# A change to a kernel

A Trainium2 kernel in raw Bass. Each change is traced through the code before it is run; then its result is given, and at the end why.

## The inputs

From the reference program:

~~~python
D_MODEL = 2048
BATCH = 1
SEQ = 256
DEPTH = 1
D_HGRN = D_MODEL // 2
HGRN_HEAD_DIM = 128
HGRN_HEADS = D_HGRN // HGRN_HEAD_DIM
D_CONV = D_MODEL - D_HGRN
D_MIX = D_HGRN + D_CONV
CONV_WIDTH = 3
CHUNK = 64
D_FF = -(-8 * D_MODEL // (3 * 256)) * 256
EPS = 1e-6
SPLIT_SIZES = (D_HGRN, D_HGRN, D_HGRN, D_HGRN, D_HGRN, D_CONV, D_CONV, D_CONV)
D_IN_PROJ = sum(SPLIT_SIZES)
SPLIT_OFFSETS = [int(o) for o in np.cumsum(SPLIT_SIZES)[:-1]]
N_HEADS_MLA = 8
Q_LORA_RANK = 512
KV_LORA_RANK = 512
QK_NOPE_DIM = 128
QK_ROPE_DIM = 64
QK_HEAD_DIM = QK_NOPE_DIM + QK_ROPE_DIM
V_HEAD_DIM = 128
MLA_WIDTH = N_HEADS_MLA * V_HEAD_DIM
N_HEADS_SB = 8
SB_HEAD_DIM = 128
SB_WIDTH = N_HEADS_SB * SB_HEAD_DIM
D_FF_2 = -(-8 * D_MODEL // (3 * 256)) * 256
D_IN = Q_LORA_RANK + KV_LORA_RANK + QK_ROPE_DIM + 3 * SB_WIDTH + 2 * D_MODEL
Q_BLOCK = 128
ROPE_THETA = 10000.0
_drawn_inputs = setup_inputs
def setup_inputs(seed=0):
    out = dict(first_inputs(seed))
    for name, value in second_inputs(seed + 1).items():
        if name != "x":
            out[name + "_2"] = value
    return out
def setup_inputs(seed=0):
    import zlib
    import numpy as np
    out = dict(_drawn_inputs(seed))
    spreads = {}
    factors = {'hgrn_norm_w': 6.934,
     'ffn_norm_w': 4.356,
     'final_norm_w': 2.677,
     'g_norm1_2': 7.138,
     'g_norm2_2': 4.209,
     'g_q_latent_2': 8.0,
     'g_kv_latent_2': 8.0,
     'g_q_head_2': 8.0,
     'g_k_head_2': 8.0}
    for name, (base, spread) in spreads.items():
        noise = np.random.default_rng([zlib.crc32(name.encode()), seed]).standard_normal(out[name].shape)
        drawn = base * np.exp(spread * noise) if base else spread * noise
        out[name] = __import__('jax').numpy.asarray(drawn.astype(out[name].dtype))
    for name, factor in factors.items():
        out[name] = (out[name] * factor).astype(out[name].dtype)
    return out
~~~

## The kernel

This version passes the check below. Parts that the changes do not touch are left out, as marked.

~~~python
from contextlib import ExitStack
from dataclasses import dataclass
import numpy as np
import concourse.bass as bass
from concourse import mybir
P = 128
S = 256
D = 2048
KT = D // P
EPS = 1e-6
BIG = -1.0e30
ALU = mybir.AluOpType
ACT = mybir.ActivationFunctionType
F32 = mybir.dt.float32
F32R = mybir.dt.float32r
I32 = mybir.dt.int32
AX_X = mybir.AxisListType.X
RAW = 4
HL = 4
AHEAD = HL - 1
NSTAT = 320
SKEW = 4
SPARE = 4
WARM = 14
LIFE = 14
KB = 1024
VEC_COLS = (
# ... lines 28 to 31 left out
VEC_AT = {}
NVEC = 0
# ... lines 34 to 36 left out
PARTS = ((0, 6), (6, 11))
ADA_BATCHES = (range(8), range(8, 16), range(16, 20), range(20, 24))
XT_AT = (0, 2, 4, 6, 8, 10, 12, 16)
# ... lines 40 to 51 left out
    def add(kind, arg, name, nb, groups, lhs, kts=None):
        kts = kts or [4 * g + i for g in groups for i in range(4)]
        blocks.append(Block(kind, arg, name, nb, tuple(groups), lhs, tuple(kts), len(blocks)))
    def ffn(f, w_gu, w_dn, lhs):
        for part, (f0, f1) in enumerate(PARTS):
            for j in range(f0, f1):
                add("fgate", (f, j), w_gu, j, range(4), lhs)
                add("fup", (f, j), w_gu, 11 + j, range(4), lhs)
            for j in range(4):
                add("fdown", (f, part, j), w_dn, j, range(f0, f1), "a", list(range(4 * (f1 - f0))))
    at = {"q": 0, "ff": 2, "fb": 4, "i": 6, "gate": 8, "b": 10, "c": 12, "h": 14}
    for g in range(2):
        for kind in ("q", "ff", "fb", "i", "gate", "c", "h", "b"):
# ... lines 65 to 95 left out
        self.at = {(b.kind,) + b.arg: b for b in self.blocks}
# ... lines 97 to 132 left out
    def start_of(self, *key):
        b = self.at[key]
        return next(c for c, ch in enumerate(self.chunks) if ch[0] is b and ch[1] == 0)
# ... lines 136 to 180 left out
    def end(self, *key):
        return self.last[self.at[key].index, 1] + 1
    def begin(self, *key):
        return self.first[self.at[key].index]
    def buffers(self):
        self.buf, self.after, ring = {}, {}, []
# ... lines 187 to 214 left out
    def unit_free(self, u):
        if u in self.ada_base:
            return self.ada_base[u] + 1
        return self.split_at[self.last_chunk[u]] + 1
class Dry:
    def __getattr__(self, name):
        def op(*args, **kwargs):
            return self
        return op
class Counts:
    def __init__(self, sem):
        self.sem, self.sems = sem, {}
        self.value, self.n = {}, {}
        self.bank, self.banks = {}, 0
        self.real = False
    def of(self, name):
        if name not in self.sems:
            self.sems[name] = self.sem("s_" + name)
        return self.sems[name]
    def ev(self, name, *key):
        self.n[name] = self.n.get(name, 0) + 1
        if not self.real:
            assert (name,) + key not in self.value, (name, key)
            self.value[(name,) + key] = self.n[name]
        return self.of(name), 1
    def on(self, name, *key):
        if not self.real:
            return self.of(name), 1
        return self.of(name), self.value[(name,) + key]
    def again(self):
        self.real, self.n, self.banks = True, {}, 0
def two_block_kernel(nc, a, out):
    ctx = ExitStack()
    with ctx:
        def sem(name):
            return ctx.enter_context(nc.semaphore(name))
        pl = Plan({n: v.shape[0] for n, v in a.items()})
        bk = Counts(sem)
        ev, on = bk.ev, bk.on
        top = [nc.sbuf_base + (-nc.sbuf_base) % 64]
        def nbytes(shape):
            return int(np.prod(shape[1:])) * 4
        def at(name, shape, dt, offset):
            assert offset + nbytes(shape) <= nc.sbuf_usable_end, (name, offset)
            return nc.alloc_sbuf_tensor_at(name, shape, dt, offset=offset)
        def take(n):
            o = top[0]
            top[0] += n + (-n) % 64
            return o
        def new(name, shape, dt=F32):
            return at(name, shape, dt, take(nbytes(shape)))
        raw = [new(f"raw{i}", [P, 4, 512]) for i in range(RAW)]
        whi = [new(f"whi{i}", [P, 2, 512], F32R) for i in range(HL)]
        wlo = [new(f"wlo{i}", [P, 2, 512], F32R) for i in range(HL)]
        x_at = take(16 * KB)
        x = at("x", [P, 2, D], F32, x_at)
        hH = new("hH", [P, KT, S], F32R)
        hL = new("hL", [P, KT, S], F32R)
        ident = new("ident", [P, P])
        ones_r = new("ones_r", [P, P], F32R)
        sel = new("sel", [P, P])
        vec = new("vec", [P, NVEC])
        grope = new("grope", [P, 2, 64])
        cosd = new("cosd", [P, 2, 64])
        sind = new("sind", [P, 2, 64])
        kpe = new("kpe", [P, 2, 64])
        stat = new("stat", [P, NSTAT])
        adaF = new("adaF", [P, 96])
        posi = new("posi", [P, 2], I32)
        freq = new("freq", [P, 32])
        T = [new(f"tmp{i}", [P, 512]) for i in range(7)]
        ada_at = take(4 * KB)
        AD = [at(f"adacc{i}", [P, 512], F32, ada_at + 2 * KB * i) for i in range(2)]
        arena = top[0]
        mix_at = top[0]
        mH = new("mH", [P, KT, S], F32R)
        mL = new("mL", [P, KT, S], F32R)
        xT = at("xT", [P, KT, S], F32, mix_at)
        Qx = at("Qx", [P, 2, 1024], F32, x_at)
        Kx = at("Kx", [P, 2, 1024], F32, x_at + 8 * KB)
        qT = new("qT", [P, 1024])
        TA = new("TA", [P, 2048])
        TB = new("TB", [P, 1024])
        ST = new("ST", [P, 2, 4, P])
        sx_at = top[0]
        SX = new("SX", [P, 2, 4, P])
        KC = at("KC", [P, 1024], F32, sx_at)
        Vv = new("Vv", [P, 2, 512])
        Gg = new("Gg", [P, 2, 512])
        U = new("U", [P, 4, S + 2])
        msk = new("msk", [P, 7, P], I32)
        top[0] = arena
        aH_at = top[0]
        aH = new("aH", [P, 24, S], F32R)
        aL_at = top[0]
        aL = new("aL", [P, 24, S], F32R)
        for i, kt in enumerate((20, 0, 4, 8)[:SPARE]):
            whi.append(at(f"xhi{i}", [P, 2, 512], F32R, aH_at + kt * KB))
            wlo.append(at(f"xlo{i}", [P, 2, 512], F32R, aL_at + kt * KB))
        fwB = new("fwB", [P, D])
        gtB = new("gtB", [P, D])
        gT = new("gT", [P, 32])
        grow = nc.dram_tensor("grow", (2, D), F32, kind="Internal").ap()
        AUX = [new("aux", [P, 512]), T[4]] + AD
        FT = new("turned", [P, 2, 512])
        across = nc.dram_tensor("across", (2, 2, P, 512), F32, kind="Internal").ap()
        top[0] = arena
        r1 = top[0]
        qn = new("qn", [P, 8, S])
        kn = new("kn", [P, 8, S])
        qr = new("qr", [P, 8, S])
        kr = new("kr", [P, 4, S])
        vm = new("vm", [P, 2, 1024])
        yaH = at("yaH", [P, 8, S], F32R, r1)
        yaL = at("yaL", [P, 8, S], F32R, r1 + 8 * KB)
        ybH = at("ybH", [P, 8, S], F32R, r1 + 16 * KB)
        ybL = at("ybL", [P, 8, S], F32R, r1 + 24 * KB)
        ya_at = top[0]
        ya = new("ya", [P, 8, S])
        r3 = top[0]
        qs = new("qs", [P, 8, S])
        ks = new("ks", [P, 8, S])
        vs = new("vs", [P, 2, 1024])
        amask = new("amask", [P, 2, 384])
        late_part = new("late_part", [P, P])
        NS = [at(f"square{m}", [P, 512], F32, ya_at + 2 * KB * m) for m in range(2)]
        gl_at = [r1 + 32 * KB, ya_at, ya_at + 4 * KB] + [r3 + 4 * KB * i for i in range(5)]
        gl = [at(f"gl{i}", [P, 2, 512], F32, o) for i, o in enumerate(gl_at)]
        cqH = at("cqH", [P, 4, S], F32R, r3)
        cqL = at("cqL", [P, 4, S], F32R, r3 + 4 * KB)
        ckH = at("ckH", [P, 4, S], F32R, r3 + 8 * KB)
        ckL = at("ckL", [P, 4, S], F32R, r3 + 12 * KB)
        banks = [ctx.enter_context(nc.psum_tensor(f"bank{i}", [P, 512], F32)) for i in range(8)]
        halves = {"h1": (hH, hL), "mix": (mH, mL), "h2": (hH, hL), "a": (aH, aL), "h3": (hH, hL),
                  "cq": (cqH, cqL), "ck": (ckH, ckL), "ya": (yaH, yaL), "yb": (ybH, ybL), "me": (hH, hL),
                  "h4": (hH, hL)}
        def visit(v):
            return sem_visit, v + 1
        def acc(b, m):
            return banks[2 * (b.index % 2) + m]
        def summed(b, m):
            return acc(b, m)[:, :].rearrange("p (a b) -> p b a", b=2)
        def plain(t):
            return t.rearrange("p (b a) -> p b a", b=2)
        def acc_free(b, m):
            return sem_acc[2 * (b.index % 2) + m], 1
        def acc_read(b, m):
            return sem_acc[2 * (b.index % 2) + m], pl.acc_n[b.index, m] + 1
        def next_bank(e, *key):
            n = bk.banks
            bk.banks += 1
            bk.bank[key] = n
            if n >= 4:
                e.wait_ge(sem_side[n % 4], n // 4)
            return banks[4 + n % 4]
        def side(*key):
            return banks[4 + bk.bank.get(key, 0) % 4]
        def side_free(*key):
            return sem_side[bk.bank.get(key, 0) % 4], 1
        def side_read(*key):
            n = bk.bank.get(key, 0) if not bk.real else bk.bank[key]
            return sem_side[n % 4], n // 4 + 1
        def raw_here(u):
            return sem_raw[u % RAW], 16 * (u // RAW + 1)
        sem_visit = bk.of("visit")
        sem_acc = [sem(f"s_acc{i}") for i in range(4)]
        sem_side = [sem(f"s_side{i}") for i in range(4)]
        sem_raw = [sem(f"s_raw{i}") for i in range(RAW)]
        sem_first = [sem(f"s_first{i}") for i in range(5)]
        sem_xT = [sem(f"s_xT{i}") for i in range(7)]
        sem_x1, sem_vec, sem_late, sem_pos = sem("s_x1"), sem("s_vec"), sem("s_late"), sem("s_pos")
        sem_row, sem_gt = sem("s_row"), sem("s_gt")
        sem_away, sem_back = sem("s_away"), sem("s_back")
        sem_ident, sem_fw, sem_am, sem_out = sem("s_ident"), sem("s_fw"), sem("s_am"), sem("s_out")
        def vc(name, i=0, n=1):
            return vec[:, VEC_AT[name] + i:VEC_AT[name] + i + n]
        stat_n = [0]
        def cols(n):
            b = stat_n[0]
            stat_n[0] += n
            assert stat_n[0] <= NSTAT
            return b
        def sc(b, n=1):
            return stat[:, b:b + n]
        b_half, b_warm = cols(16), cols(1)
        b_c, b_e, b_lb, b_om = cols(16), cols(16), cols(16), cols(16)
        b_quad, ssq, b_r1, b_r2 = cols(4), cols(8), cols(2), cols(2)
        b_o, b_s = [cols(8), cols(8)], [cols(8), cols(8)]
        b_ss, b_mm, b_r3, b_r34 = cols(16), cols(4), cols(2), cols(2)
        b_A1, b_A2, b_r5, b_pf = cols(16), cols(16), cols(2), cols(2)
        b_li, b_lr = [cols(2), cols(2)], [cols(2), cols(2)]
        b_kss, b_qss = cols(2), cols(16)
        b_nr = {"q": cols(16), "k": cols(16)}
        b_ni = {k: cols(8) for k in (("q", 0), ("q", 1), ("k", 0), ("k", 1))}
        b_mx = [cols(6) for _ in range(3)]
        b_rr = cols(2)
        def f(ap):
            return ap.bitcast(F32)
        def v4(t):
            return t[:, :].rearrange("p (a b) -> p a b", a=4)
        def v8(t):
            return t[:, :].rearrange("p (a b) -> p a b", a=8)
        def by_token(ap):
            return ap.rearrange("p k (i t) -> p i k t", t=32)
        def in_turn(m):
            return FT[:, m, :].rearrange("p (i k t) -> p i k t", i=4, k=4)
        def tok_half(t3, m):
            return t3.rearrange("p (a b) -> p a b", a=4)[:, :, P * m:P * m + P]
        def pair_ap(t, base, n, h):
            ap = t[:, :, :]
            return bass.AP(tensor=ap.tensor, offset=ap.offset + base,
                           ap=[list(ap.ap[0]), [2 * h, n // (2 * h)], [1024 + h, 2], [1, h]])
        def narrow(t, side_by_side, lo):
            if not side_by_side:
                return t.rearrange("p (k n) -> p k n", n=64)
            return t.rearrange("p a b -> p (a b)").rearrange("p (k h n) -> p k h n", h=2, n=64)[:, :, lo, :]
        SQ = T + AD[:1]
        def ev_tmp(b, m):
            return T[2 * (b.index % 2) + m]
        def ffn_tmp(j, m):
            return T[2 * (j % 2) + m]
        H0 = [pl.end("fb", g) + 6 for g in range(2)]
        SELECT = pl.begin("ff", 0) + 9
        ROPE0 = pl.begin("fgate", 1, 8) + 4
        QR0 = pl.end("uqr")
        MLA0 = pl.begin("heads", "qs", 0) + 6
        SPLIT0 = MLA0 + 3 * 7 + 8
        SB0 = pl.end("heads", "ks", 1) + 4
        GT0 = {2: pl.end("sb", 0) + 2, 5: pl.ada_done[23] + 2}
        SK = pl.skew
        SLOTS = len(pl.visits) + 4
        blocks = pl.blocks
        def live(s):
            for b in blocks:
                t = s - pl.last[b.index, 1] - 1
                if 0 <= t < LIFE:
                    yield b, t
        def late0(b):
            return 5 if b.index == 0 else 0
        ups = [b for b in blocks if b.kind == "fup" and b.arg[1] + 1 not in (PARTS[0][1], PARTS[1][1])]
        def sent(b):
            return sem_away, 32 * (ups.index(b) + 1)
        def landed(b):
            return sem_back, 64 * (ups.index(b) + 1)
        def hlev(u):
            lev = (u - 3) // 3 - 1
            return lev if u % 3 == 0 and -1 <= lev <= 6 else None
        EVT = ("q", "h", "b")
        def ada_part(js):
            i = ADA_BATCHES.index(js)
            whole = kpe[:, :, :].rearrange("p a b -> p (a b)") if i == 0 else late_part[:, :]
            return whole[:, 64 * (i == 3):64 * (i == 3) + 16 * len(js)]
        def tensor_program(e):
            def turn(o, i, n=P):
                return e.transpose(o, i, ident[0:n, 0:n])
            def turn_tokens(b, m, key):
                t, o = ev_tmp(b, m), next_bank(e, *key)
                for k in range(4):
                    ins = turn(o[:, P * k:P * k + P], t[:, P * k:P * k + P])
                ins.then_inc(*ev("pe_turn", *key))
            def turn_pair(src, k0, key):
                o = next_bank(e, *key)
                for i in range(2):
                    for m in range(2):
                        ins = turn(o[:, P * (2 * i + m):P * (2 * i + m) + P], src(m)[:, P * (k0 + i):P * (k0 + i) + P])
                ins.then_inc(*ev("pe_turn", *key))
            def block_side(b, t):
# ... lines 482 to 492 left out
                elif kind == "out" and t in (2, 3):
                    e.wait_ge(*on("dve_x1", b.index, 1))
                    turn_pair(lambda m: x[:, m, :], 4 * b.arg[0] + 2 * (t - 2), (b.index, t - 2))
                elif kind == "fup" and t == 2 and b not in ups:
                    f_, j = b.arg
                    for m in range(2):
                        e.wait_ge(*acc_read(b, m))
                        o = next_bank(e, b.index, m)
                        for k in range(4):
                            ins = turn(o[:, P * k:P * k + P], ffn_tmp(j, m)[:, P * k:P * k + P])
                        ins.then_inc(*ev("pe_turn", b.index, m))
                elif kind == "latent" and t == 4:
# ... lines 505 to 581 left out
            def mla_head(h, t):
                if t == 0:
                    if h == 0:
                        e.wait_ge(*side_read("rope", "k", 1))
                        e.wait_ge(*side_read("rope", "q", 1))
                    o = next_bank(e, "mla", h, "score")
                    for lo, hi, qa, ke in ((0, 128, 0, 128), (128, 384, 128, 256)):
                        e.matmul(o[:, lo:hi], qn[:, h, qa:qa + P], kn[:, h, 0:ke], start=True, stop=False)
                        ins = e.matmul(o[:, lo:hi], qr[:, h, qa:qa + P], kr[:, h // 2, 0:ke], start=False, stop=True)
                    ins.then_inc(*ev("pe_head", "mla", h, "score"))
                else:
                    values(h, vm, "mla", t, on("dve_head", "mla", h, "p"))
            def sb_head(h, t):
                if t == 0:
                    if h == 0:
                        e.wait_ge(*side_read(pl.at["heads", "ks", 1].index, 1))
                    o = next_bank(e, "sb", h, "score")
                    e.matmul(o[:, 0:P], qs[:, h, 0:P], ks[:, h, 0:P], start=True, stop=True)
                    e.matmul(o[:, P:384], qs[:, h, P:S], ks[:, h, :], start=True, stop=True).then_inc(
                        *ev("pe_head", "sb", h, "score"))
                else:
                    values(h, vs, "sb", t, on("dve_head", "sb", h, "p"))
# ... lines 604 to 641 left out
            def norm_first(w, m, p):
                y, c0 = T[2 * m + p // 2], S * (p % 2)
                if p < 2:
                    e.wait_ge(*on("dve_norm", w, m, "y0", p))
                elif p == 2:
                    e.wait_ge(*on("act_norm", w, m, "y1"))
                o = next_bank(e, "norm", w, m, p)
                turn(o[:, 0:P], y[:, c0:c0 + P])
                turn(o[:, P:S], y[:, c0 + P:c0 + S]).then_inc(*ev("pe_norm", w, m, p))
            def norm_rest(w, j, p):
                if p == 0:
                    e.wait_ge(*on("act_norm", w, j, "rest"))
                    e.wait_ge(*on("dve_norm", w, j, "rest"))
                o = next_bank(e, "norm", w, j, p)
                for i in range(2):
                    for m in range(2):
                        c0 = S * p + P * i
                        ins = turn(o[:, P * (2 * i + m):P * (2 * i + m) + P], T[2 * (j - 2) + m][:, c0:c0 + P])
                ins.then_inc(*ev("pe_norm", w, j, p))
            def amid(v):
                for w, v0 in enumerate(SK):
                    k = v - v0
                    if k == 7:
                        norm_first(w, 0, 2)
                        norm_first(w, 0, 3)
                    elif k in (11, 12):
                        norm_first(w, 1, 2 * (k - 11))
                        norm_first(w, 1, 2 * (k - 11) + 1)
                    elif 14 <= k <= 17:
                        norm_rest(w, 2 + (k - 14) // 2, (k - 14) % 2)
            def left_here(b, i, ci, m):
# ... lines 673 to 683 left out
                elif b.kind == "fdown" and b.arg[2] == 0 and i == 0 and kt % 4 == 0 and m == 0:
                    up = pl.at["fup", b.arg[0], PARTS[b.arg[1]][0] + kt // 4]
                    for m_ in range(2):
                        e.wait_ge(*(on("dve_aL", up.index, m_) if up in ups else side_read(up.index, m_)))
                elif (b.kind == "latent" and b.arg == (0,) or b.kind == "fgate" and b.arg == (2, 0)) and (
                        i == 0 or (kt, m) == (1, 1)):
# ... lines 690 to 705 left out
            def pairs(w, i):
                return w[:, i, :].rearrange("p (b a) -> p a b", b=2)
# ... lines 708 to 748 left out
        def scalar_program(e):
            def cast(c):
# ... lines 751 to 754 left out
                if c == 0:
                    for k in range(2):
                        e.wait_ge(sem_first[k], 16)
                        e.copy(whi[i][:, k:k + 1, :], raw[0][:, k:k + 1, :]).then_inc(*ev("act_hi", c, k))
                        feature(1 + k)
                    return
# ... lines 761 to 764 left out
                if b.kind == "kpe":
                    for k, w in enumerate((whi, wlo)):
                        e.copy(narrow(w[i][:, :, :], True, 0), narrow(raw[u % RAW][:, k, :], False, 0)).then_inc(
                            *ev("act_hi", c, k))
                    return
                e.copy(whi[i][:, :, :], raw[u % RAW][:, 2 * hf:2 * hf + 2, :]).then_inc(*ev("act_hi", c, 0))
            def feature(kt):
                if kt in XT_AT:
                    e.wait_ge(sem_xT[XT_AT.index(kt)], 16)
                e.activation(hH[:, kt, :], xT[:, kt, :], ACT.Copy, bias=0.0, scale=vc("attn_norm_w", kt)).then_inc(
                    *ev("act_h1", kt))
            def scaled_high(hi, key, k0, gname):
                o = side(*key)
                e.wait_ge(*on("pe_turn", *key))
                for i in range(2):
                    ins = e.activation(hi[:, k0 + i, :], o[:, S * i:S * i + S], ACT.Copy, bias=0.0, scale=vc(gname, k0 + i))
                ins.then_inc(*ev("act_half", *key))
            def block_side(b, t):
# ... lines 783 to 800 left out
                elif kind in ("q", "h") and t == 2:
                    for m in range(2):
                        e.wait_ge(*on("pe_turn", b.index, m))
                        d = tok_half(qT[:, :], m) if kind == "q" else U[:, :, 1 + P * m:1 + P * m + P]
                        e.copy(d, v4(side(b.index, m))).then_inc(*side_free(b.index, m))
                elif kind in ("ff", "fb") and t in (2, 3):
                    m, z = t - 2, int(kind == "ff")
# ... lines 808 to 812 left out
                elif kind == "b" and t == 3:
                    g = b.arg[0]
                    for m in range(2):
                        e.wait_ge(*side_read(b.index, m))
                        e.copy(mH[:, 8 + 4 * g:12 + 4 * g, P * m:P * m + P], v4(T[5 + m])).then_inc(
                            *ev("act_half", b.index, m))
                elif kind == "out" and t == 1:
                    j = b.arg[0]
                    for m in range(2):
                        e.wait_ge(*on("dve_x1", b.index, m))
                        e.activation(acc(b, m)[:, :], x[:, m, 512 * j:512 * j + 512], ACT.Square, bias=0.0, scale=1.0,
                                     accum_out=sc(ssq + 4 * m + j)).then_inc(*acc_free(b, m))
                elif kind == "out" and t in (2, 3):
                    scaled_high(hH, (b.index, t - 2), 4 * b.arg[0] + 2 * (t - 2), "ffn_norm_w")
                elif kind == "fgate" and t == 0:
                    f_, j = b.arg
                    e.wait_ge(*visit(end))
                    if b.arg == (1, 0):
                        e.wait_ge(*on("pool_pow", "r2"))
                    for m in range(2):
                        e.activation(plain(ffn_tmp(j, m)[:, :]), summed(b, m), ACT.Sigmoid, bias=0.0,
                                     scale=sc(b_r2 + m) if f_ == 1 else 1.0).then_inc(*ev("act_sig", b.index, m))
                elif kind == "fup" and t == 3 and b in ups:
                    for m in range(2):
                        e.wait_ge(*on("dve_turned", b.index, m))
                        for q in range(4):
                            for i in range(4):
                                ins = e.copy(FT[32 * q:32 * q + 32, m, P * i:P * i + P],
                                             ffn_tmp(b.arg[1], m)[32 * i:32 * i + 32, P * q:P * q + P])
                        ins.then_inc(*ev("act_moved", b.index, m))
                elif kind == "fup" and t == 11 and b in ups:
                    f_, j = b.arg
                    k0 = 4 * (j - PARTS[j >= 6][0])
                    for m in range(2):
                        e.wait_ge(*on("act_moved", b.index, m))
                        e.copy(by_token(aH[:, k0:k0 + 4, P * m:P * m + P]), in_turn(m)).then_inc(
                            *ev("act_half", b.index, m))
                elif kind == "fup" and t == 2 and b not in ups:
                    f_, j = b.arg
                    k0 = 4 * (j - PARTS[j >= 6][0])
                    for m in range(2):
                        e.wait_ge(*on("pe_turn", b.index, m))
                        e.copy(aH[:, k0:k0 + 4, P * m:P * m + P], v4(side(b.index, m))).then_inc(
                            *ev("act_half", b.index, m))
                elif kind == "fdown" and b.arg[:2] == (1, 1) and b.arg[2] < 3 and t == 1:
                    j = b.arg[2]
                    for m in range(2):
                        o = acc(b, m)[:, :]
                        e.wait_ge(*on("dve_fin", j, m, "s"))
                        e.activation(o, T[5 + m][:, :], ACT.Square, bias=0.0, scale=1.0, accum_out=sc(b_ss + 8 * m + j)).then_inc(
                            *ev("act_fin", j, m))
                        e.wait_ge(*on("dve_fin", j, m, "x"))
                        e.wait_ge(*on("act_fin", j, m))
                        e.activation(o, x[:, m, 512 * j:512 * j + 512], ACT.Square, bias=0.0, scale=1.0,
                                     accum_out=sc(b_ss + 8 * m + 4 + j)).then_inc(*acc_free(b, m))
                elif kind == "latent" and t == 0:
                    e.wait_ge(*visit(end))
                    for m in range(2):
                        e.copy(plain(ev_tmp(b, m)[:, :]), summed(b, m)).then_inc(*ev("act_evac", b.index, m))
                    for m in range(2):
                        e.wait_ge(*on("act_evac", b.index, m))
# ... lines 874 to 884 left out
                elif kind == "kpe" and t == 0:
                    e.wait_ge(*visit(end))
                    e.copy(ev_tmp(b, 0)[:, 0:S], acc(b, 0)[:, 0:S]).then_inc(*acc_free(b, 0))
                elif kind == "kpe" and t == 2:
                    e.wait_ge(*side_read(b.index))
# ... lines 890 to 893 left out
                elif kind in ("vs", "uv") and t == 0:
                    e.wait_ge(*visit(end))
                    d, n = (vs if kind == "vs" else vm), b.arg[0]
                    for m in range(2):
                        e.copy(plain(d[:, m, 512 * n:512 * n + 512]), summed(b, m)).then_inc(*acc_free(b, m))
                elif kind == "uqr" and t == 0:
                    e.wait_ge(*visit(end))
                    for m in range(2):
                        e.copy(plain(AD[m][:, :]), summed(b, m)).then_inc(*acc_free(b, m))
                elif kind == "uqr" and t == 1:
                    for m in range(2):
# ... lines 905 to 907 left out
                elif kind == "nope" and t == 0:
                    e.wait_ge(*visit(end))
                    for m in range(2):
                        e.copy(plain(ev_tmp(b, m)[:, :]), summed(b, m)).then_inc(*acc_free(b, m))
                elif kind == "nope" and t == 1:
                    for m in range(2):
# ... lines 914 to 926 left out
                elif kind == "heads" and t == 0:
                    e.wait_ge(*visit(end))
                    for m in range(2):
                        e.copy(plain(ev_tmp(b, m)[:, :]), summed(b, m)).then_inc(*acc_free(b, m))
                elif kind == "heads" and t == 2:
                    d, n = (qs if b.arg[0] == "qs" else ks), b.arg[1]
                    for m in range(2):
                        e.wait_ge(*on("pe_turn", b.index, m))
                        e.copy(d[:, 4 * n:4 * n + 4, P * m:P * m + P], v4(side(b.index, m))).then_inc(
                            *side_free(b.index, m))
                elif kind == "gl" and t == (3 if b.arg[0] == 3 else 0):
# ... lines 938 to 946 left out
                elif kind == "sb" and t in (2, 3):
                    m, j = t - 2, b.arg[0]
                    e.wait_ge(*on("pe_turn", b.index, m))
                    e.copy(hH[:, 4 * j:4 * j + 4, P * m:P * m + P], v4(side(b.index, m))).then_inc(
                        *ev("act_half", b.index, m))
                elif kind == "out2" and b.arg[0] < 3 and t == 1:
# ... lines 953 to 957 left out
            def hgrn(g, u):
                lev = hlev(u)
                if lev == -1:
                    for m in range(2):
                        e.wait_ge(*on("pe_hgrn", g, -1, m))
                        e.copy(ST[:, m, :, :], v4(side("lev", g, -1, m))).then_inc(*side_free("lev", g, -1, m))
                elif u == 4:
                    e.copy(KC[:, :], pair_ap(Kx, 0, 1024, 1)).then_inc(*ev("act_kc", g, 0))
                elif hlev(u - 1) is not None and hlev(u - 1) < 6:
                    lev = hlev(u - 1)
                    e.wait_ge(*on("pe_hgrn", g, lev, 1))
                    e.wait_ge(*on("dve_hgrn", g, lev, "u4"))
                    e.copy(KC[:, :], pair_ap(Kx, 0, 1024, 2 << lev)).then_inc(*ev("act_kc", g, lev + 1))
                elif u in (27, 28):
                    z = u - 27
                    e.wait_ge(*on("pe_sx", g, z))
                    e.copy(SX[:, z, :, :], v4(side("sx", g, z))).then_inc(*side_free("sx", g, z))
                elif u in (29, 30):
                    m = u - 29
# ... lines 977 to 981 left out
            def mla_head(h, t):
                s, k = T[4 + h % 3], b_mx[h % 3]
                if t == 1:
                    e.wait_ge(*on("dve_head", "mla", h, "max"))
                    e.activation(s[:, 0:P], s[:, 0:P], ACT.Exp, bias=sc(k), scale=1.0, accum_out=sc(k + 2))
                    e.activation(s[:, P:384], s[:, P:384], ACT.Exp, bias=sc(k + 1), scale=1.0,
                                 accum_out=sc(k + 3)).then_inc(*ev("act_head", "mla", h, "exp"))
                elif t == 6:
                    e.wait_ge(*on("pe_head", "mla", h, "y"))
                    e.copy(ya[:, h, :], side("mla", h, "y")[:, 0:S]).then_inc(*side_free("mla", h, "y"))
            def sb_head(h, t):
                s, l = T[4 + h % 3][:, 0:384], T[h % 2][:, 0:384]
                if t == 1:
                    e.wait_ge(*side_read("sb", h, "score"))
                    e.activation(l, s, ACT.Sigmoid, bias=0.0, scale=-1.0).then_inc(*ev("act_head", "sb", h, "l"))
                    e.activation(s, s, ACT.Sigmoid, bias=0.0, scale=1.0).then_inc(*ev("act_head", "sb", h, "beta"))
                elif t == 6:
                    e.wait_ge(*on("pe_head", "sb", h, "y"))
                    e.copy(ybH[:, h, :], side("sb", h, "y")[:, 0:S]).then_inc(*ev("act_half", "sb", h))
            def turned_weights(key, h):
                e.wait_ge(*on("pe_head", key, h, "turn"))
                e.copy(T[4 + h % 3][:, 0:384], side(key, h, "turn")[:, 0:384]).then_inc(*side_free(key, h, "turn"))
            def side_work(s):
                for b, t in live(s):
# ... lines 1006 to 1024 left out
                for which, base in (("q", QR0 + 11), ("k", QR0 + 23)):
                    if s in (base, base + 1):
# ... lines 1027 to 1029 left out
                        if which == "q":
# ... lines 1031 to 1033 left out
                            e.copy(d[0:64, :, 0, :], o[0:64])
                            e.copy(d[64:128, :, 1, :], o[64:128]).then_inc(*side_free("rope", which, m))
                        else:
                            e.copy(kr[:, :, sl], o).then_inc(*side_free("rope", which, m))
                for h in range(8):
                    for key, base, head in (("mla", MLA0, mla_head), ("sb", SB0, sb_head)):
# ... lines 1040 to 1044 left out
                if 0 <= s - SPLIT0 < 4:
                    i = s - SPLIT0
                    if i == 0:
                        e.wait_ge(*on("pe_head", "mla", 7, "y"))
                        e.wait_ge(*side_read("mla", 7, "y"))
                    e.copy(yaH[:, 2 * i:2 * i + 2, :], ya[:, 2 * i:2 * i + 2, :]).then_inc(*ev("act_half", "ya", i))
                for w, v0 in enumerate(SK):
                    boundary(w, s - v0)
# ... lines 1053 to 1079 left out
                def y1(m):
                    e.wait_ge(*on("pool_pow", "norm", w, m))
                    e.activation(T[2 * m + 1][:, :], x[:, m, 512:1024], ACT.Copy, bias=0.0, scale=sc(b_r + m)).then_inc(
                        *ev("act_norm", w, m, "y1"))
                def shifted(key, aux, k0, n, second=False):
                    o = side("norm", w, *key)
                    e.wait_ge(*on("pe_norm", w, *key))
                    for i in range(int(second), 2):
                        sl = slice(n * i, n * i + n)
                        ins = e.activation(aux[:, sl], o[:, sl], ACT.Identity, bias=adaF[:, sh + k0 + i:sh + k0 + i + 1],
                                           scale=sc(b_A + k0 + i))
                    ins.then_inc(*side_free("norm", w, *key))
                def rest_y(j):
                    if j == 3:
                        e.wait_ge(*on("pe_norm", w, 1, 3))
                    e.activation(T[2 * (j - 2)][:, :], x[:, 0, 512 * j:512 * j + 512], ACT.Copy, bias=0.0,
                                 scale=sc(b_r)).then_inc(*ev("act_norm", w, j, "rest"))
# ... lines 1097 to 1139 left out
        def vector_program(e):
# ... lines 1141 to 1160 left out
            def feature(kt):
                e.wait_ge(*on("act_h1", kt))
                e.scalar_tensor_tensor(hL[:, kt, :], xT[:, kt, :], vc("attn_norm_w", kt), f(hH[:, kt, :]), ALU.mult,
                                       ALU.subtract).then_inc(*ev("dve_h1", kt))
            def scaled_low(hi, lo, key, k0, gname):
                o = side(*key)
                e.wait_ge(*on("act_half", *key))
                for i in range(2):
                    ins = e.scalar_tensor_tensor(lo[:, k0 + i, :], o[:, S * i:S * i + S], vc(gname, k0 + i),
                                                 f(hi[:, k0 + i, :]), ALU.mult, ALU.subtract)
                ins.then_inc(*side_free(*key))
            def mean(key, o, n, div):
                e.tensor_scalar(sc(o, n), sc(o, n), 1.0 / div, EPS, ALU.mult, ALU.add).then_inc(*ev("dve_mean", *key))
# ... lines 1174 to 1199 left out
                def add(o, i, name):
                    e.tensor_tensor(o, o, i, ALU.add).then_inc(*ev("dve_x0", name))
# ... lines 1202 to 1225 left out
            def block_side(b, t):
# ... lines 1227 to 1301 left out
                elif kind == "fgate" and t == 0:
# ... lines 1303 to 1307 left out
                    for m in range(2):
                        d, o = plain(ffn_tmp(j, m)[:, :]), summed(b, m)
                        e.wait_ge(*on("act_sig", b.index, m))
                        if f_ == 1:
                            e.scalar_tensor_tensor(d, o, sc(b_rr + m), d, ALU.mult, ALU.mult).then_inc(*acc_free(b, m))
                        else:
                            e.tensor_tensor(d, o, d, ALU.mult).then_inc(*acc_free(b, m))
                elif kind == "fup" and t == 0:
                    f_, j = b.arg
                    e.wait_ge(*visit(end))
                    for m in range(2):
                        e.wait_ge(*acc_read(pl.at["fgate", f_, j], m))
                        if b not in ups:
                            d = plain(ffn_tmp(j, m)[:, :])
                            e.tensor_tensor(d, summed(b, m), d, ALU.mult).then_inc(*acc_free(b, m))
                            continue
                        if ups.index(b):
                            e.wait_ge(*on("dve_aL", ups[ups.index(b) - 1].index, m))
                        for i in range(2):
                            s = ffn_tmp(j, m)[:, S * i:S * i + S].rearrange("p (k q c) -> p k q c", k=2, q=4)
                            d = FT[:, m, :].rearrange("p (q k c) -> p k q c", q=4, k=4)[:, 2 * i:2 * i + 2, :, :]
                            o = acc(b, m)[:, :].rearrange("p (k q c i) -> p i k q c", k=2, q=4, i=2)[:, i, :, :, :]
                            ins = e.tensor_tensor(d, o, s, ALU.mult)
                        ins.then_inc(*acc_free(b, m))
                elif kind == "fup" and t == 1 and b in ups:
                    for m in range(2):
                        e.wait_ge(*acc_read(b, m))
                        e.transpose(ffn_tmp(b.arg[1], m)[:, :], FT[:, m, :]).then_inc(*ev("dve_turned", b.index, m))
                elif kind == "fup" and t == 12 and b in ups:
                    f_, j = b.arg
                    k0 = 4 * (j - PARTS[j >= 6][0])
                    for m in range(2):
                        hi, lo = (by_token(w[:, k0:k0 + 4, P * m:P * m + P]) for w in (aH, aL))
                        e.wait_ge(*on("act_half", b.index, m))
                        e.tensor_tensor(lo, in_turn(m), f(hi), ALU.subtract).then_inc(*ev("dve_aL", b.index, m))
                elif kind == "fup" and t == 3 and b not in ups:
                    f_, j = b.arg
                    k0 = 4 * (j - PARTS[j >= 6][0])
                    for m in range(2):
                        sl = slice(P * m, P * m + P)
                        e.wait_ge(*on("act_half", b.index, m))
                        e.tensor_tensor(aL[:, k0:k0 + 4, sl], v4(side(b.index, m)), f(aH[:, k0:k0 + 4, sl]),
                                        ALU.subtract).then_inc(*side_free(b.index, m))
                elif kind == "fdown" and b.arg[:2] == (1, 0) and t == 0:
                    j = b.arg[2]
                    e.wait_ge(*visit(end))
                    for m in range(2):
                        d = x[:, m, 512 * j:512 * j + 512]
                        e.tensor_tensor(plain(d), plain(d), summed(b, m), ALU.add).then_inc(*acc_free(b, m))
                elif kind == "fdown" and b.arg[:2] == (1, 1) and b.arg[2] < 3 and t == 0:
# ... lines 1358 to 1434 left out
                elif kind == "mla" and t == 0:
                    j = b.arg[0]
                    e.wait_ge(*visit(end))
                    for m in range(2):
                        if m == 0:
                            e.wait_ge(*acc_read(pl.at["gl", j], 1))
                        e.tensor_tensor(plain(ffn_tmp(j, m)[:, :]), summed(b, m), plain(gl[j][:, m, :]), ALU.mult).then_inc(
                            *acc_free(b, m))
                elif kind == "sb" and t == 0:
# ... lines 1444 to 1465 left out
            def final_norm(b, m):
                j = b.arg[2]
                d, s, sl = x[:, m, 512 * j:512 * j + 512], T[5 + m][:, :], slice(512 * j, 512 * j + 512)
                e.tensor_tensor(plain(s), plain(d), summed(b, m), ALU.add).then_inc(*ev("dve_fin", j, m, "s"))
                e.wait_ge(*on("dve_fin", j, m, "s"))
                e.tensor_tensor(d, s, fwB[:, sl], ALU.mult).then_inc(*ev("dve_fin", j, m, "x"))
# ... lines 1472 to 1485 left out
            def rotate(o, src, aux, m, heads, key):
                def part(ap, i):
                    return ap[:, :, 32 * i:32 * i + 32]
                if key == ("k", 0):
                    e.wait_ge(*on("dve_rope", "tables"))
                for i in range(2):
                    sn = sind[:, m, 32 * i:32 * i + 32].unsqueeze(1).to_broadcast([P, heads, 32])
                    e.tensor_tensor(part(aux, i), part(src, 1 - i), sn, ALU.mult)
                e.tensor_tensor(o, src, cosd[:, m, :].unsqueeze(1).to_broadcast([P, heads, 64]), ALU.mult).then_inc(
                    *ev("dve_rope", key, "cos"))
                e.wait_ge(*on("dve_rope", key, "cos"))
                e.tensor_tensor(o, o, aux, ALU.add).then_inc(*ev("dve_rope", key, "done"))
            def rope_tables(k):
                A, K = T[5][:, 0:P], T[6][:, 0:P]
# ... lines 1500 to 1586 left out
            def carry(g, lev, t4, z, half, tz, name):
                h, n2, cur = 1 << lev, 512 >> lev, (TA, TB)[lev % 2]
                tv = cur[:, 0:2048 >> lev].rearrange("p (z n two) -> p z n two", z=2, two=2)
                o = t4[:, z, :].rearrange("p (n two i) -> p n two i", two=2, i=h)[:, :, half, :]
                d = tv[:, tz, :, 1 - half].unsqueeze(2).to_broadcast([P, n2, h])
                if lev:
                    e.wait_ge(*on("dve_hgrn", g, lev - 1, name))
                elif t4 is Qx:
                    e.wait_ge(*on("dve_hgrn", g, "q", z))
                e.tensor_tensor(o, o, d, ALU.mult).then_inc(*ev("dve_hgrn", g, lev, name))
            def pick(g, lev, m):
                e.wait_ge(*on("pe_hgrn", g, lev, m))
                if lev == 0:
                    e.wait_ge(*side_read("lev", g, -1, m))
                    e.wait_ge(sem_late, 32)
                mk = msk[:, lev, :].unsqueeze(1).to_broadcast([P, 4, P])
                e.copy_predicated(ST[:, m, :, :], mk, v4(side("lev", g, lev, m))).then_inc(*side_free("lev", g, lev, m))
# ... lines 1604 to 1641 left out
            def gate_row(part):
                e.wait_ge(*on("dve_ada", 8 if part == 2 else 20, "done"))
                e.transpose(gT[:, :], adaF[:, 32 * (part // 2):32 * (part // 2) + 32]).then_inc(*ev("dve_gt", part))
# ... lines 1645 to 1690 left out
                def add(m):
                    e.wait_ge(*visit(pl.last[b.index, m]))
                    if w == 0:
                        final_norm(b, m)
                    else:
                        gated_add(b, 2, 3, m)
# ... lines 1697 to 1712 left out
                def y0(m):
                    e.wait_ge(*on("pool_pow", "norm", w, m))
                    for i in range(2):
                        sl = slice(S * i, S * i + S)
                        e.tensor_scalar(T[2 * m][:, sl], x[:, m, sl], sc(b_r + m), None, ALU.mult).then_inc(
                            *ev("dve_norm", w, m, "y0", i))
                def halved(key, aux, k0, tl, n):
                    z = aux[:, 0:2 * n].rearrange("p (a b) -> p a b", a=2)
                    hi, lo = hH[:, k0:k0 + 2, tl], hL[:, k0:k0 + 2, tl]
                    e.wait_ge(*side_read("norm", w, *key))
                    e.tensor_copy(hi, z).then_inc(*ev("dve_norm", w, *key, "hi"))
                    e.wait_ge(*on("dve_norm", w, *key, "hi"))
                    e.tensor_tensor(lo, z, f(hi), ALU.subtract).then_inc(*ev("dve_norm", w, *key, "lo"))
                def piece(m, p):
                    halved((m, p), AUX[p], 2 * p, slice(P * m, P * m + P), P)
                def rest_y(j):
                    if j == 3:
                        e.wait_ge(*on("pe_norm", w, 1, 3))
                    e.tensor_scalar(T[2 * (j - 2) + 1][:, :], x[:, 1, 512 * j:512 * j + 512], sc(b_r + 1), None,
                                    ALU.mult).then_inc(*ev("dve_norm", w, j, "rest"))
# ... lines 1733 to 1834 left out
            def power(o, i, n, *key):
                e.wait_ge(*on("dve_mean", *key))
                e.tensor_tensor(sc(o, n), sc(i, n), sc(b_half, n), ALU.pow).then_inc(*ev("pool_pow", *key))
# ... lines 1838 to 1857 left out
            def load_xT(i):
                sl = slice(XT_AT[i], XT_AT[i + 1])
                e.dma_start(xT[:, sl, :], a["xT"][:, sl, :]).then_inc(sem_xT[i], 16)
# ... lines 1861 to 1892 left out
            def after(s):
                return next(u for u in range(RAW, len(pl.units)) if pl.unit_free(u - RAW) >= s)
# ... lines 1895 to 1933 left out
            def _(e):
                tensor_program(e)
            @block.scalar
            def _(e):
                scalar_program(e)
            @block.vector
            def _(e):
                vector_program(e)
            @block.gpsimd
            def _(e):
                gpsimd_program(e)
            @block.sync
            def _(e):
                sync_program(e)
NBLOCKS = {"w_in": 16, "w_out": 4, "w_gu": 22, "w_down": 4, "w_ada": 24, "w_in2a": 2, "w_in2b": 14, "w_kpe": 1,
           "w_uq": 3, "w_ukv": 4, "w_mla": 4, "w_sb": 4, "w_out2": 4, "w_gu2": 22, "w_down2": 4}
def kernel(**inputs):
    import concourse.bacc as _bacc
    from concourse.bass_utils import run_bass_kernel_spmd as _run
    arrays = layout(inputs)
    nc = _bacc.Bacc("TRN2", target_bir_lowering=False, num_devices=1)
    out = declare(nc, arrays)
    two_block_kernel(nc, *out)
    r = _run(nc, [{f"in_{n}_dram": v for n, v in arrays.items()}], core_ids=[0])
    return r.results[0]["out_0_dram"]
def declare(nc, arrays):
    a = {}
    for name, v in arrays.items():
        a[name] = nc.dram_tensor(f"in_{name}_dram", v.shape, mybir.dt.from_np(v.dtype), kind="ExternalInput").ap()
    a["x"] = a["x"].rearrange("(m p) d -> p m d", p=P)
    o = nc.dram_tensor("out_0_dram", (1, S, D), F32, kind="ExternalOutput").ap()
    return a, o.rearrange("o (m p) d -> p (o m) d", p=P)
def layout(inputs):
    i = {k: np.asarray(v) for k, v in inputs.items()}
    def units(w):
        k, n = w.shape
        u = w.reshape(k // 512, 4, P, n // 512, 512).transpose(3, 0, 2, 1, 4)
        return np.ascontiguousarray(u).reshape(-1, P, 2048)
    def feat(v):
        return np.ascontiguousarray(v.reshape(-1, P).T)
# ... lines 1974 to 2020 left out
~~~

## The check

Each version is built for the chip and then run in the instruction-level simulator with its race detector on. The run must end, and the outputs must be finite and agree with the reference within bounds. A version can fail by a data race, a semaphore race, a deadlock, NaN or inf, wrong values, a read of memory that it has not written, or a refusal by the build. The simulator fills memory that was never written with NaN and refuses most reads of bytes that still belong to an earlier tile.

## Change 1, to the kernel above

~~~diff
--- before.py
+++ after.py
@@ -282,7 +282,8 @@
         adaF = new("adaF", [P, 96])
         posi = new("posi", [P, 2], I32)
         freq = new("freq", [P, 32])
-        T = [new(f"tmp{i}", [P, 512]) for i in range(7)]
+        T2 = [new(f"two{i}", [P, 2, 512]) for i in range(2)]
+        T = [t[:, m, :] for t in T2 for m in range(2)] + [new(f"tmp{i}", [P, 512]) for i in range(4, 7)]
         ada_at = take(4 * KB)
         AD = [at(f"adacc{i}", [P, 512], F32, ada_at + 2 * KB * i) for i in range(2)]
         arena = top[0]
@@ -317,7 +318,6 @@
         grow = nc.dram_tensor("grow", (2, D), F32, kind="Internal").ap()
         AUX = [new("aux", [P, 512]), T[4]] + AD
         FT = new("turned", [P, 2, 512])
-        across = nc.dram_tensor("across", (2, 2, P, 512), F32, kind="Internal").ap()
         top[0] = arena
         r1 = top[0]
         qn = new("qn", [P, 8, S])
@@ -384,7 +384,6 @@
         sem_xT = [sem(f"s_xT{i}") for i in range(7)]
         sem_x1, sem_vec, sem_late, sem_pos = sem("s_x1"), sem("s_vec"), sem("s_late"), sem("s_pos")
         sem_row, sem_gt = sem("s_row"), sem("s_gt")
-        sem_away, sem_back = sem("s_away"), sem("s_back")
         sem_ident, sem_fw, sem_am, sem_out = sem("s_ident"), sem("s_fw"), sem("s_am"), sem("s_out")
         def vc(name, i=0, n=1):
             return vec[:, VEC_AT[name] + i:VEC_AT[name] + i + n]
@@ -452,10 +451,9 @@
         def late0(b):
             return 5 if b.index == 0 else 0
         ups = [b for b in blocks if b.kind == "fup" and b.arg[1] + 1 not in (PARTS[0][1], PARTS[1][1])]
-        def sent(b):
-            return sem_away, 32 * (ups.index(b) + 1)
-        def landed(b):
-            return sem_back, 64 * (ups.index(b) + 1)
+        MOVES = tuple((q, i) for q in range(4) for i in range(4))
+        def moved(b, q, i):
+            return FT[32 * q:32 * q + 32, :, P * i:P * i + P], T2[b.arg[1] % 2][32 * i:32 * i + 32, :, P * q:P * q + P]
         def hlev(u):
             lev = (u - 3) // 3 - 1
             return lev if u % 3 == 0 and -1 <= lev <= 6 else None
@@ -832,19 +830,19 @@
                     for m in range(2):
                         e.activation(plain(ffn_tmp(j, m)[:, :]), summed(b, m), ACT.Sigmoid, bias=0.0,
                                      scale=sc(b_r2 + m) if f_ == 1 else 1.0).then_inc(*ev("act_sig", b.index, m))
-                elif kind == "fup" and t == 3 and b in ups:
-                    for m in range(2):
-                        e.wait_ge(*on("dve_turned", b.index, m))
-                        for q in range(4):
-                            for i in range(4):
-                                ins = e.copy(FT[32 * q:32 * q + 32, m, P * i:P * i + P],
-                                             ffn_tmp(b.arg[1], m)[32 * i:32 * i + 32, P * q:P * q + P])
-                        ins.then_inc(*ev("act_moved", b.index, m))
-                elif kind == "fup" and t == 11 and b in ups:
+                elif kind == "fup" and 2 <= t < 8 and b in ups:
+                    if t == 2:
+                        for m in range(2):
+                            e.wait_ge(*on("dve_turned", b.index, m))
+                    for q, i in MOVES[3 * t - 6:3 * t - 3]:
+                        ins = e.copy(*moved(b, q, i))
+                    if t == 7:
+                        ins.then_inc(*ev("act_moved", b.index))
+                elif kind == "fup" and t == 8 and b in ups:
                     f_, j = b.arg
                     k0 = 4 * (j - PARTS[j >= 6][0])
-                    for m in range(2):
-                        e.wait_ge(*on("act_moved", b.index, m))
+                    e.wait_ge(*on("act_moved", b.index))
+                    for m in range(2):
                         e.copy(by_token(aH[:, k0:k0 + 4, P * m:P * m + P]), in_turn(m)).then_inc(
                             *ev("act_half", b.index, m))
                 elif kind == "fup" and t == 2 and b not in ups:
@@ -1333,7 +1331,7 @@
                     for m in range(2):
                         e.wait_ge(*acc_read(b, m))
                         e.transpose(ffn_tmp(b.arg[1], m)[:, :], FT[:, m, :]).then_inc(*ev("dve_turned", b.index, m))
-                elif kind == "fup" and t == 12 and b in ups:
+                elif kind == "fup" and t == 9 and b in ups:
                     f_, j = b.arg
                     k0 = 4 * (j - PARTS[j >= 6][0])
                     for m in range(2):
~~~

### Trace

1. The hunks, in order.
- Hunk 1: `T[0..3]` become views `T2[0][:,0,:]`, `T2[0][:,1,:]`, `T2[1][:,0,:]`, `T2[1][:,1,:]` of two [128, 2, 512] fp32 tensors; `T[4..6]` stay `tmp4..tmp6`.
- Hunk 2: the DRAM tensor `across` goes.
- Hunk 3: `sem_away` and `sem_back` go.
- Hunk 4: `sent` and `landed` go; `MOVES` (16 pairs `(q, i)`) and `moved` come, giving a view of `FT` and a view of `T2[j % 2]` over both halves m.
- Hunk 5 (ScalarE): the 32 block copies at t == 3 become copies at t = 2..7 sliced from `MOVES`; `act_moved` is keyed by `b.index` alone and raised at t == 7; the `aH` copy moves from t == 11 to t == 8.
- Hunk 6 (VectorE): the `aL` subtract moves from t == 12 to t == 9.

2. Layout of `T`. Before: seven `take(2048)` calls, 14336 bytes in a row. After: 4096 + 4096 + 3 × 2048 = 14336 bytes. `T[0]` to `T[3]` sit at offsets 0, 2048, 4096, 6144 in both versions, so no address moves. `ffn_tmp(j, m) = T[2 * (j % 2) + m]` is `T2[j % 2][:, m, :]`, which is the tensor that `moved` reads. The printed uses of `T[0..3]` all slice again (`[:, :]`, `[:, 0:384]`, `[:, c0:c0 + P]`), and a [128, 512] view serves them. Some uses of `SQ` and `T` are left out.

3. Removed names. Do `across`, `sent`, `landed`, `sem_away`, `sem_back` have a user left? No printed line names them outside their definitions. `sync_program` and `gpsimd_program` are left out; the printed fup path moves the data by ScalarE copies and waits on neither semaphore.

4. Shapes of `moved`. Destination `FT[32q:32q+32, :, 128i:128i+128]` is [32, 2, 128]; source `T2[..][32i:32i+32, :, 128q:128q+128]` is [32, 2, 128]. The middle step is 512 elements inside a row of 1024, so it stays in the partition. The Trainium skill, SBUF — State Buffer, says that partitions come from dim 0 alone and later dims step along the partition, which is what these patterns need. Start partitions are 0, 32, 64, 96, the same pairs as before. Both operands are fp32 in SBUF, legal for ScalarE.

5. The slices of `MOVES`, by hand, `MOVES[3t-6:3t-3]`:
- t = 2: [0:3], (0,0) (0,1) (0,2)
- t = 3: [3:6], (0,3) (1,0) (1,1)
- t = 4: [6:9]; t = 5: [9:12]
- t = 6: [12:15], (3,0) (3,1) (3,2)
- t = 7: [15:18], cut to one entry, (3,3)

That is 5 × 3 + 1 = 16 copies, each covering both m, so all 32 old blocks are written. At t = 7 the loop runs once, `ins` is bound and `act_moved` rises once per block. The old key `(b.index, m)` has no printed waiter left; the one wait at t == 8 uses the new key.

6. Branch order. `kind == "fup" and 2 <= t < 8 and b in ups` precedes `t == 2 and b not in ups`; the `ups` test keeps them apart. All t ≤ 9 lie below `LIFE = 14`.

7. Start of the moves. The copies read `T2[j % 2]`, written by `e.transpose(ffn_tmp(..), FT[:, m, :])`, and write `FT`, read by that same transpose. At t == 2 ScalarE waits on `dve_turned` for both m before the first copy; copies at t = 3..7 are issued after those waits. Both hazards are closed there.

8. End of the moves toward `aH` and `aL`. At t == 8 `e.wait_ge(*on("act_moved", b.index))` precedes the read `in_turn(m)`. The increment sits on the last copy only, as the old one did per m; the Trainium skill, PSUM — Partial Sum Buffer, calls the ScalarE queue strict FIFO. VectorE at t == 9 waits on `act_half`, which follows `act_moved`. The next `ups` block writes `FT` after `on("dve_aL", ups[..-1].index, m)`, per m, and `dve_aL` for either m follows `act_moved`, hence all 16 copies. `FT` is ordered on every side.

9. Next writer of `T2[j % 2]`. It is the sigmoid of fgate j + 2 on ScalarE, `e.activation(plain(ffn_tmp(j, m)...), summed(b, m), ACT.Sigmoid...)`. Blocks run fgate j, fup j, fgate j+1, fup j+1, fgate j+2. Each has 16 k-tiles; `whi` holds two k-tiles per chunk, so 8 chunks a block, and with `pl.last[b.index, m]` per half m a block spans at least 8 visits. `Plan` is left out, so the exact count is not formed. The old code gives a bound: fup j+1 at t == 0 waited on `dve_aL` of fup j, issued at t == 12 in the same VectorE program, so two blocks span more than about 12 slots. Fgate j+2 ends three blocks on, past 18 slots, while the last read of `T2` is at t == 7. In ScalarE program order the reads come first, and the wait on `act_moved` at t == 8 completes them before the sigmoid is issued. No overlap remains.

10. Fgate j+1 ends one block after fup j, perhaps during t = 2..9. It writes `T2[(j+1) % 2]`, the other tensor, and does not touch `FT`. The non-`ups` fup blocks (j = 5, j = 10) use `ffn_tmp` and PSUM side banks, not `FT`; j = 5 has the other parity from j = 4. After j = 4, the next parity-0 writer is fgate 6, behind fup 5 and four fdown blocks. After j = 9, later users of `T[2]`, `T[3]` come after fdown, which waits on `dve_aL` in `left_here`.

11. Earlier writes of `aH` and `aL`. Three slots earlier, do they meet a live reader? `xhi`/`xlo` alias `aH`/`aL` at k-tiles 20, 0, 4, 8, two k-tiles each. Fup (f, 0) writes k-tiles 0..3 at t == 8, fup 1 writes 4..7, fup 2 writes 8..11. When those spare buffers are in use is decided in lines of `Plan`, `buffers` included, and of `cast` that are left out. The printed lines show no wait here in either version. The t == 8 copy is ordered after `dve_turned`, which follows `acc_read(b, m)` and `visit(end)`, so every matmul up to the end of fup j is complete. Matmuls in visits after that end are covered only by waits in `cast`; a spare buffer still in use there would race, and nothing printed shows one. For part 1, fup 6 rewrites k-tiles 0..3 after the part-0 fdown blocks, which precede it on TensorE, so `visit(end)` covers their reads.

12. Wait cycles. ScalarE at t == 2 waits on VectorE's t == 1; VectorE at t == 9 waits on ScalarE's t == 8. Each wait points at an earlier slot. `dve_turned` depends on `visit(end)` and on `dve_aL` of the previous block, both earlier still. `dve_aL` now comes three slots sooner, which loosens the TensorE wait in `left_here`. Values come from the dry pass of `Counts` in issue order, so the thresholds follow the new order. `ups` is walked in block order, and one engine raises each of `dve_turned`, `act_moved`, `act_half` and `dve_aL`.

13. Weighing. Addresses are unchanged, the 16 moves cover every block, and each printed hazard on `FT` and `T2` has a wait. The riskiest new access is the string of reads of `T2[j % 2]` and writes of `FT` spread over t = 2..7, closed at the front by `on("dve_turned", b.index, m)` for both m and at the back by `e.wait_ge(*on("act_moved", b.index))`. What stays possible, not shown, is a race of the earlier `aH` write with a spare weight buffer, then a left-out use of `T[0..3]` that needs a tensor handle. The forecast is a pass.

Verdict before the run: it passes the check (chance of passing: 85 in 100).

### Result

The version passed the check. It also gave the right result on a Trainium2 chip.

## Why change 1 passed

A near version read memory that it had not written, or went out of bounds:

~~~text
RuntimeError: Attempt to read data for sbuf tensor two0_83 (id: 40) accessed memory that's potentially conflicting with
  - tmp0_76 (line 259, 
~~~

From that version to this one:

~~~diff
--- before.py
+++ after.py
@@ -283,7 +283,6 @@
         posi = new("posi", [P, 2], I32)
         freq = new("freq", [P, 32])
-        t_at = top[0]
-        T = [new(f"tmp{i}", [P, 512]) for i in range(7)]
-        T2 = [at(f"two{i}", [P, 2, 512], F32, t_at + 4 * KB * i) for i in range(2)]
+        T2 = [new(f"two{i}", [P, 2, 512]) for i in range(2)]
+        T = [t[:, m, :] for t in T2 for m in range(2)] + [new(f"tmp{i}", [P, 512]) for i in range(4, 7)]
         ada_at = take(4 * KB)
         AD = [at(f"adacc{i}", [P, 512], F32, ada_at + 2 * KB * i) for i in range(2)]
~~~

The place most likely to break is `moved`, which reads both halves m of `T2[b.arg[1] % 2]` in one ScalarE copy. Those bytes are written through `ffn_tmp(j, m)`, last by `e.transpose(ffn_tmp(b.arg[1], m)[:, :], FT[:, m, :])`. The line that keeps it right is `T = [t[:, m, :] for t in T2 for m in range(2)] + ...`: `T[0..3]` are views of `two0` and `two1`, so writer and reader name the same tensor.

The near version allocated `tmp0..tmp6` with `new` and laid `two{i}` over them with `at(..., t_at + 4 * KB * i)`. The addresses are the same: `two0` covers the 4096 bytes of `tmp0` and `tmp1`. Every printed write went under the `tmp` names and the read went under `two0`. The message says this: a read of `two0_83` conflicting with `tmp0_76`. The reading instruction is not named; it is likely the first `e.copy(*moved(b, q, i))`, of a block with even j.

The deciding rule comes from the message and from the diff, which changes no wait: most reads, this one among them, are refused while the bytes belong to another tensor, whatever waits order them. The order itself is given by `on("dve_turned", b.index, m)` for both m at t == 2 and by `on("act_moved", b.index)` at t == 8. The near version on a chip: not run.

The trace in hindsight. Step 2 decided it, finding that `ffn_tmp(j, m)` is `T2[j % 2][:, m, :]`, the tensor that `moved` reads; steps 5, 7 and 8 closed coverage (16 copies, both halves) and ordering. One count in step 11 is false: each `xhi`/`xlo` buffer is [128, 2, 512] fp32, 4096 bytes a partition, and a k-tile of `aH` or `aL` is 256 × 4 = 1024 bytes, so each buffer covers four k-tiles (20..23, 0..3, 4..7, 8..11), not two; the verdict did not turn on it. Step 9 rested on the left-out `Plan` and took its slot spacing by inference from the old waits; step 3 rested on the left-out `sync_program` and `gpsimd_program`; step 11 left `buffers` and `cast` open. The pass with the race detector on settles, for this check, the race of the earlier `aH` write with the `xhi`/`xlo` buffers, the unseen uses of `T[0..3]` as views, and leftover users of the removed names.

To carry over. When a change reads several temporaries through one wider tensor, check under which tensor name the bytes were last written: the simulator refused the read where the wide tensor was a second allocation over the same bytes, and passed it where the narrow ones were views of the wide one.
